# A change to a kernel

A Trainium2 kernel in raw Bass. Each change is traced through the code before it is run; then its result is given, and at the end why.

## The inputs

From the reference program:

~~~python
D_MODEL = 1024
BATCH = 1
SEQ = 256
DEPTH = 1
MEM_LEN = 256
EPS = 1e-5
NEG = -1e30
RET_HEADS = 4
RET_DK = 64
RET_DV = 128
RET_CHUNK = 128
MOBA_HEADS = 8
MOBA_HD = 64
MOBA_BLOCK = 256
MOBA_TOPK = 3
MOBA_QCHUNK = 32
MEM_HEADS = 4
MEM_HD = 128
N_BRANCH = 3
N_EXPERTS = 32
TOP_K = 4
D_FF = D_MODEL
SWIGLU_LIMIT = 7.0
SWIGLU_ALPHA = 1.702
MOE_BLOCK = 256
RET_Q = RET_HEADS * RET_DK
RET_V = RET_HEADS * RET_DV
MOBA_W = MOBA_HEADS * MOBA_HD
MEM_W = MEM_HEADS * MEM_HD
IN_SPLITS = (RET_Q, RET_Q, RET_V, RET_V, MOBA_W, MOBA_W, MOBA_W, MEM_W, N_BRANCH * D_MODEL)
D_IN = sum(IN_SPLITS)
SPLIT_POINTS = tuple(int(v) for v in np.cumsum(IN_SPLITS)[:-1])
kernel_name = "hybrid_retention_moba_memory_moe"
_drawn_inputs = setup_inputs
def setup_inputs(seed: int = 0) -> dict:
    key = jax.random.key(seed)
    ks = jax.random.split(key, 24)
    f32 = jnp.float32
    def nrm(k, shape, fan_in):
        return jax.random.normal(k, shape, f32) * (fan_in ** -0.5)
    def gain(k, shape):
        return 1.0 + 0.02 * jax.random.normal(k, shape, f32)
    L = DEPTH
    return {
        "x": jax.random.normal(ks[0], (BATCH, SEQ, D_MODEL), f32),
        "mem": jax.random.normal(ks[1], (BATCH, MEM_LEN, D_MODEL), f32),
        "g_mix": gain(ks[2], (L, D_MODEL)),
        "w_in": nrm(ks[3], (L, D_MODEL, D_IN), D_MODEL),
        "b_gate": 0.01 * jax.random.normal(ks[4], (L, N_BRANCH * D_MODEL), f32),
        "g_ret_out": gain(ks[5], (L, RET_DV)),
        "g_moba_q": gain(ks[6], (L, MOBA_HD)),
        "g_moba_k": gain(ks[7], (L, MOBA_HD)),
        "g_mem": gain(ks[8], (L, D_MODEL)),
        "w_mem_kv": nrm(ks[9], (L, D_MODEL, 2 * MEM_W), D_MODEL),
        "g_mem_q": gain(ks[10], (L, MEM_HD)),
        "g_mem_k": gain(ks[11], (L, MEM_HD)),
        "w_br_ret": nrm(ks[12], (L, RET_V, D_MODEL), RET_V),
        "w_br_moba": nrm(ks[13], (L, MOBA_W, D_MODEL), MOBA_W),
        "w_br_mem": nrm(ks[14], (L, MEM_W, D_MODEL), MEM_W),
        "w_out": nrm(ks[15], (L, D_MODEL, D_MODEL), D_MODEL),
        "g_ffn": gain(ks[16], (L, D_MODEL)),
        "w_router": nrm(ks[17], (L, D_MODEL, N_EXPERTS), D_MODEL),
        "b_router": 0.01 * jax.random.normal(ks[18], (L, N_EXPERTS), f32),
        "w_mlp1": nrm(ks[19], (L, N_EXPERTS, D_MODEL, 2 * D_FF), D_MODEL),
        "b_mlp1": 0.01 * jax.random.normal(ks[20], (L, N_EXPERTS, 2 * D_FF), f32),
        "w_mlp2": nrm(ks[21], (L, N_EXPERTS, D_FF, D_MODEL), D_FF),
        "b_mlp2": 0.01 * jax.random.normal(ks[22], (L, N_EXPERTS, D_MODEL), f32),
    }
def setup_inputs(seed=0):
    import zlib
    import numpy as np
    out = dict(_drawn_inputs(seed))
    spreads = {}
    factors = {'b_gate': 3.87,
     'g_moba_q': 11.473,
     'g_moba_k': 2.851,
     'g_mem': 4.56,
     'g_mem_q': 2.995,
     'g_mem_k': 2.812,
     'b_mlp1': 21.599,
     'b_mlp2': 24.789,
     'g_ret_out': 5.028,
     'b_router': 3.814,
     'g_ffn': 2.829}
    for name, (base, spread) in spreads.items():
        noise = np.random.default_rng([zlib.crc32(name.encode()), seed]).standard_normal(out[name].shape)
        drawn = base * np.exp(spread * noise) if base else spread * noise
        out[name] = __import__('jax').numpy.asarray(drawn.astype(out[name].dtype))
    for name, factor in factors.items():
        out[name] = (out[name] * factor).astype(out[name].dtype)
    return out
~~~

## The kernel

This version passes the check below. Parts that the changes do not touch are left out, as marked.

~~~python
import concourse.bass as bass
from concourse import mybir
from contextlib import ExitStack
F32 = mybir.dt.float32
F32R = mybir.dt.float32r
I32 = mybir.dt.int32
U32 = mybir.dt.uint32
ALU = mybir.AluOpType
ACT = mybir.ActivationFunctionType
AX = mybir.AxisListType
P = 128
S = 256
TT = S // P
D = 1024
KC = D // P
# ... lines 16 to 19 left out
NE = 32
TOPK = 4
FF2 = 2 * D
LIMIT, ALPHA = 7.0, 1.702
SL = 64
# ... lines 25 to 27 left out
GROUPS = [("rqk", KC), ("mq", KC), ("mk", KC), ("cq", KC), ("ck", KC), ("rv", KC), ("cv", KC), ("mv", KC), ("rg", KC)]
GROUPS += [(f"gate{i}", KC) for i in range(6)]
BRANCH_ORDER = [(n, br) for n in range(2) for br in ("moba", "ret", "mem")]
GROUPS += [(f"br_{br}{n}", 4) for n, br in BRANCH_ORDER]
GROUPS += [(f"out{n}", KC) for n in range(2)]
GI = {name: i for i, (name, _) in enumerate(GROUPS)}
W_IN_COL = {"rqk": 0, "rv": 512, "rg": 1024, "mq": 1536, "mk": 2048, "mv": 2560, "cq": 3072,
            **{f"gate{i}": 3584 + 512 * i for i in range(6)}}
UNITS = [(g, hk) for g, (_, kc) in enumerate(GROUPS) for hk in range(kc // 4)]
N_MIX = len(UNITS)
UNITS_DONE = [sum(1 for (gg, _) in UNITS if gg <= g) for g in range(len(GROUPS))]
MIX_RING = 4
NATIVE_GROUPS = ("rqk",)
# ... lines 41 to 43 left out
SPLIT_UNITS = [m for m, (g, _) in enumerate(UNITS) if GROUPS[g][0] not in NATIVE_GROUPS]
MIX_HL = 2
SPLIT_3 = SPLIT_UNITS.index(UNITS_DONE[GI["gate5"]])
HI_SLOT = [k % MIX_HL if k < SPLIT_3 else (0, 2, 1)[(k - SPLIT_3) % 3] for k in range(len(SPLIT_UNITS))]
HI_LAST = [max([i for i in range(k) if HI_SLOT[i] == HI_SLOT[k]], default=None) for k in range(len(SPLIT_UNITS))]
assert N_MIX % MIX_RING == 0 and HI_SLOT[SPLIT_3 - 1] == MIX_HL - 1
W1U, W2U = 4, 2
IU = W1U + W2U
LOOPED = NE - 2
LOADS = [("up", 0, u) for u in range(W1U)]
# ... lines 54 to 64 stand in the diff
HEADS = [("moba", h) for h in range(MOBA_H)] + [("mem", h) for h in range(MEM_H)]
NH = len(HEADS)
SLOTS = ["mv", "rg"] + [f"gate{i}" for i in range(6)]
def out_block(a):
    br, h = HEADS[a]
    return (br, h // 2) if br == "moba" else (br, h)
def schedule():
# ... lines 72 to 79 left out
               "mk": tasks(*[("qT", "mq", t) for t in tiles], ("ret_s", 0), ("ret_s", 1)),
               "cq": tasks(*[("qT", "mk", t) for t in tiles]),
               "ck": tasks(*[("qT", "cq", t) for t in tiles]),
               "rv": tasks(*[("qT", "ck", t) for t in tiles]),
# ... lines 84 to 110 left out
    for i, (n, br) in enumerate(BRANCH_ORDER):
# ... lines 112 to 114 left out
    steps += [("group", "out0")] + tasks(*[("yT", 1, t) for t in tiles]) + [("rest", "out0")]
    steps += [("split", rest.pop(0)), ("split", rest.pop(0)), ("half", "out0")]
    steps += [("group", "out1")] + tasks(*[("xT", t, 0) for t in tiles])
# ... lines 118 to 124 stand in the diff
LATE_DVE = {(LATE_END, END): LATE[3:]}
NORMS = ["x", "mem", "mq", "mk", "cq", "ck", "ret0", "ret1", "x2"]
SQUARES = [2, 2, 1, 1, 1, 1, 1, 1, 4]
# ... lines 128 to 133 left out
STEPS = schedule()
TASKS = {s[1:]: n for n, s in enumerate([s for s in STEPS if s[0] == "task"])}
N_TASKS = len(TASKS)
def host_constants():
# ... lines 138 to 147 left out
    alibi = np.zeros((P, 384))
# ... lines 149 to 166 left out
def build(nc, a, out):
    ctx = ExitStack()
    with ctx:
        def sem(name):
            return ctx.enter_context(nc.semaphore(name))
        def sb(name, shape, dt=F32, scope=ctx):
            return scope.enter_context(nc.sbuf_tensor(name, shape, dt))
# ... lines 174 to 185 stand in the diff
        first.close()
        hT = sb("hT", [P, KC, S])
        first = ExitStack()
        mTl = sb("mTl", [P, KC, S], F32R, scope=first)
        first.close()
        hx = sb("hx", [P, TT, D])
        first = ExitStack()
        mTh = sb("mTh", [P, KC, S], F32R, scope=first)
        first.close()
        mT = sb("mT", [P, KC, S])
        misc = sb("misc", [P, MISC])
        ident, before, ones, slotn = (misc[:, i * P:(i + 1) * P] for i in range(4))
# ... lines 198 to 203 left out
        gffn = sb("gffn", [P, D])
# ... lines 205 to 228 left out
        tabT = sb("tabT", [NE, 2, S])
        PG = sb("PG", [P, 2, TT, MAX_ITEMS])
        posi, gi = PG[:, 0, :, :], PG[:, 1, :, :]
# ... lines 232 to 257 stand in the diff
        sq = gates[:, 0, 0:D]
        rgs = mem[:, 1, :].rearrange("p (t n) -> p t n", t=TT)
        tmp = V["rv"]
        hTf = PTs[:, :].rearrange("p (k s) -> p k s", s=S)
        y = hx
# ... lines 263 to 293 stand in the diff
        banks = [PS[:, i * 512:(i + 1) * 512] for i in range(8)]
        pair = [PS[:, i * 1024:(i + 1) * 1024].rearrange("p (t n) -> p t n", t=TT) for i in range(2)]
        def bank(key):
# ... lines 297 to 302 stand in the diff
        memT_in = sem("memT_in")
        hTf_done, eps2_done, rx_sq_done = sem("hTf_done"), sem("eps2_done"), sem("rx_sq_done")
        norm_done = sem("norm_done")
        mem_in, const_in, table_in, bcast_in, b1_in, b2_in = (sem(n) for n in ("mem_in", "const_in", "table_in", "bcast_in", "b1_in", "b2_in"))
        unit_used = sem("unit_used")
        task_done = sem("task_done")
        pair_free = [sem(f"pair_free{i}") for i in range(2)]
        bank_read = [sem(f"bank_read{i}") for i in range(4)]
        sq_done, sd_done = sem("sq_done"), sem("sd_done")
# ... lines 312 to 317 left out
        y_done = sem("y_done")
        x2_done = sem("x2_done")
        silu_done = sem("silu_done")
        xt_done = sem("xt_done")
        lg_parts, lg_copied = sem("lg_parts"), sem("lg_copied")
        row0_done, logits_done = sem("row0_done"), sem("logits_done")
        late_done = sem("late_done")
# ... lines 325 to 332 left out
        b1h, b1l = sem("b1h"), sem("b1l")
        zeroed = sem("zeroed")
        up_used, down_used = sem("up_used"), sem("down_used")
# ... lines 336 to 343 left out
        sc_pe, sc_add = sem("sc_pe"), sem("sc_add")
# ... lines 345 to 349 left out
        def sigmoid_gate(act, i):
            act.wait_ge(pair_sem(f"gate{i}"), GI[f"gate{i}"] // 2 + 1)
            act.activation(gates[:, :, 512 * i:512 * i + 512], gates[:, :, 512 * i:512 * i + 512], ACT.Sigmoid).then_inc(sig_done, 1)
# ... lines 353 to 357 left out
        def late_in_sbuf(eng, key):
            n = LATE.index(key)
            eng.wait_ge(late_read[n % 2], n // 2 + 1)
        def late_bank(key):
            return banks[6 + LATE.index(key) % 2]
        def read_sem(key):
            return bank_read[TASKS[key] % 4]
        def pair_sem(g):
            return pair_free[GI[g] % 2]
# ... lines 367 to 378 stand in the diff
            late_in_sbuf(eng, ("off",))
            return eng.value_load(items[0:1, MAX_ITEMS:MAX_ITEMS + 1], min_val=0, max_val=MAX_ITEMS - NE - 1) + NE
        def mixer_source(g, hk):
# ... lines 382 to 386 left out
            elif name.startswith("br_"):
                w, c = a[{"ret": "w_br_ret", "moba": "w_br_moba", "mem": "w_br_mem"}[name[3:-1]]][0], 512 * int(name[-1])
            else:
                w, c = a["w_out"][0], 512 * int(name[-1])
            return w[512 * hk:512 * hk + 512, c:c + 512].rearrange("(k p) n -> p k n", p=P)
# ... lines 392 to 398 stand in the diff
                if m == 0:
                    sp.dma_start(gains[:, :], a["gains"]).then_inc(gains_in, 16)
                    for i, (k0, k1) in enumerate(PIECES):
                        sp.dma_start(xT[:, k0:k1, :], a["xT"][:, k0:k1, :]).then_inc(xT_in[i], 16)
                        for c0, c1, landed in FIRST_W[i]:
                            sp.dma_start(w[:, c0:c1, :], mixer_source(g, hk)[:, c0:c1, :]).then_inc(first_w[landed], 16)
                elif m == 1:
                    for c in range(2):
                        sp.dma_start(w[:, 2 * c:2 * c + 2, :], mixer_source(g, hk)[:, 2 * c:2 * c + 2, :]).then_inc(second_w[c], 16)
                else:
                    sp.dma_start(w, mixer_source(g, hk)).then_inc(raw_in[m % MIX_RING], 16)
                if m == 3:
                    sp.dma_start(misc[:, :], a["misc"]).then_inc(const_in, 16)
                    for t in range(TT):
                        sp.dma_start(X[:, t, :], a["x"][0, t * P:(t + 1) * P, :]).then_inc(x_half[t], 16)
                if m == 4:
# ... lines 415 to 463 stand in the diff
                    tile, landed, _ = weight_tile("down", j - 1, v)
                    load_w2(e, v, tile, landed)
            late_in_sbuf(sp, ("tab",))
            n_items = number_of_items(sp)
            with sp.Fori(LOOPED, n_items) as j:
                load_item(j)
            e = expert(n_items - 1)
            for v in range(W2U):
                kind, j, u = LOADS[len(LOADS) + v - SLOTS_N]
                sp.wait_ge(*((up_used, W1U * j + u + 1) if kind == "up" else (down_used, W2U * j + u + 1)))
                tile, landed, _ = last_down_tile(v)
                if v < W2U - 1:
                    load_w2(e, v, tile, landed)
                else:
                    for c, n, part_in in ((0, 2, landed), (2, 1, last_part[0]), (3, 1, last_part[1])):
                        rows = w2[e, 4 * v * P:(4 * v + 4) * P, :].rearrange("e (p k) n -> p (e k) n", k=4)
                        sp.dma_start(tile[:, c * D:(c + n) * D].rearrange("p (k n) -> p k n", k=n), rows[:, c:c + n, :]).then_inc(part_in, 16)
# ... lines 481 to 485 left out
        def _(pool):
# ... lines 487 to 499 left out
            pool.wait_ge(unit_used, 4)
            for i in range(7):
# ... lines 502 to 506 left out
                if i >= 2:
                    pool.wait_ge(pair_sem(f"gate{i - 2}"), GI[f"gate{i - 2}"] // 2 + 1)
                if i == 6:
                    continue
                pool.dma_start(bg[:, i % 2, :], a["b_gate"][0:1, 512 * i:512 * i + 512].to_broadcast([P, 512])).then_inc(bias_in[i % 2], 16)
# ... lines 512 to 518 stand in the diff
            pool.wait_ge(zeroed, 1)
            pool.memset(BL[:, :].bitcast(F32), 0.0).then_inc(zeroed, 1)
        @block.scalar
        def _(act):
            def roots(name, count, n):
                i = NORMS.index(name)
                act.wait_ge(sq_done, sum(SQUARES[:i + 1]))
                if SUMS[i]:
                    act.wait_ge(ss_done, sum(SUMS[:i + 1]))
                act.activation(stat[:, 1, 16 * i:16 * i + count], stat[:, 0, 16 * i:16 * i + count], ACT.Sqrt,
                               bias=eps, scale=1.0 / n).then_inc(sd_done, 1)
            def head_roots(name, heads, n):
                i, e = NORMS.index(name), TT * (name == "ck")
                act.wait_ge(sq_done, sum(SQUARES[:i + 1]))
                act.wait_ge(ss_done, sum(SUMS[:i + 1]))
                act.wait_ge(eps2_done, 1 + (name == "ck"))
# ... lines 535 to 561 left out
            for step in STEPS:
# ... lines 563 to 618 left out
                        act.wait_ge(pair_sem("rg"), GI["rg"] // 2 + 1)
# ... lines 620 to 623 left out
                else:
# ... lines 625 to 639 left out
                    elif kind == "pv":
                        br, c = key[1:]
                        act.wait_ge(task_done, TASKS[key] + 1)
                        act.activation(oTp[br][0][:, c, :], b[:, 0:S], ACT.Copy).then_inc(part_high, 1)
                    elif kind == "oT":
                        br, t = key[1:]
# ... lines 646 to 653 left out
                    elif kind == "xT":
                        t, kk = key[1:]
                        act.wait_ge(task_done, TASKS[key] + 1)
# ... lines 657 to 661 left out
                        if (t, kk) == (1, 1):
                            act.wait_ge(ss_done, sum(SUMS))
                            roots("x2", TT, D)
                            load_table(ACT.Exp, 2)
                    elif kind == "pos":
                        act.wait_ge(rout, RI["nv"])
                        for t in range(TT):
                            act.activation(e4[:, t, :], v8[:, t, 0:4], ACT.Exp, bias=nv[:, t:t + 1],
                                           accum_out=se[:, t:t + 1]).then_inc(rexp, 1)
# ... lines 671 to 682 stand in the diff
                    act.activation(sq[:, 0:512], X[:, t, 512 * n:512 * n + 512], ACT.Square,
                                   accum_out=stat[:, 1, 8 + TT * n + t:9 + TT * n + t]).then_inc(sq_done, 1)
            def gathered_rows(i):
                act.wait_ge(ga_pe, i + 1)
                act.activation(R[:, :], banks[3], ACT.Copy).then_inc(rows_act, 1)
            def output_rows(i):
                act.wait_ge(down_used, W2U * (i + 1))
                act.activation(Y[:, :], banks[2], ACT.Copy).then_inc(yc, 1)
            def scatter_matrix(i):
                act.wait_ge(st_pe, i + 1)
                act.activation(ST[:, :], banks[6][:, 0:S], ACT.Copy).then_inc(st_act, 1)
            def activations(j):
                act.wait_ge(tr_pe, j + 1)
                act.activation(AT[:, :, :].rearrange("p (h c) s -> p h c s", h=2),
                               banks[5].rearrange("p (c h s) -> p h c s", h=2, s=SL), ACT.Copy).then_inc(at, 1)
# ... lines 698 to 730 left out
        def _(dve):
# ... lines 732 to 755 left out
            def token_rows(t, n):
                half = slice(512 * n, 512 * n + 512)
# ... lines 758 to 773 left out
            for step in STEPS:
# ... lines 775 to 784 left out
                        .then_inc(rcp_done if HEADS[h][0] == "moba" else read_sem(("sc", h)), 1)
# ... lines 786 to 788 left out
                    linked(dve.tensor_tensor(V["rg"][:, :, :], V["rg"][:, :, :], rgs, ALU.mult), silu_done, 1)
                    dve.tensor_tensor(o_ret[:, :, :], o_ret[:, :, :], V["rg"][:, :, :], ALU.mult).then_inc(silu_done, 1)
                    continue
                if step[0] in ("group", "half"):
# ... lines 793 to 811 left out
                    if g in ("mq", "mk", "cq", "ck"):
                        i, hd = NORMS.index(g), (MOBA_HD if g[0] == "m" else MEM_HD)
                        heads = 512 // hd
# ... lines 815 to 838 left out
                    elif g.startswith("br_"):
                        n, br = int(g[-1]), g[3:-1]
                        gate = 2 * {"ret": 0, "moba": 1, "mem": 2}[br] + n
                        col = 512 * gate
                        half = slice(512 * n, 512 * n + 512)
# ... lines 844 to 847 left out
                        else:
                            linked(dve.tensor_tensor(tmp[:, :, :], P2, gates[:, :, col:col + 512], ALU.mult), free, GI[g] // 2 + 1)
                            k = 2 * n + (br == BRANCH_ORDER[-1][1]) + 1
                            if k % 2:
                                first = f"br_{BRANCH_ORDER[0][1]}{n}"
                                dve.wait_ge(pair_sem(first), GI[first] // 2 + 1)
                            linked(dve.tensor_tensor(y[:, :, half], y[:, :, half], tmp[:, :, :], ALU.add), y_done, k)
                    elif g.startswith("out"):
                        n = int(g[-1])
                        half = slice(512 * n, 512 * n + 512)
                        rows = {("half", "out0"): [0, 1], ("group", "out1"): [0], ("half", "out1"): [1]}.get(step, [])
                        for t in rows:
                            if n == 1 and t == 0:
                                dve.wait_ge(row0_done, 1)
                            else:
                                dve.wait_ge(unit_used, UNITS_DONE[GI[g]])
# ... lines 864 to 873 stand in the diff
                done = read_sem(key)
                blocks = b.rearrange("p (c s) -> p c s", s=P)
                if kind == "qT":
                    g, t = key[1:]
                    dst = qTs[g][:, :, t * P:(t + 1) * P]
                    dve.wait_ge(task_done, TASKS[key] + 1)
                    c = ("mq", "mk", "cq", "ck").index(g)
                    scale = {"mq": MOBA_HD ** -0.5, "cq": MEM_HD ** -0.5}.get(g, 1.0)
                    dve.tensor_scalar(dst, blocks, qgain[:, c:c + 1], scale, ALU.mult, ALU.mult).then_inc(done, 1)
                elif kind == "ret_s":
                    h = key[1]
                    dve.wait_ge(task_done, TASKS[key] + 1)
# ... lines 886 to 902 left out
                elif kind == "sc":
                    h = key[1]
                    hh, moba = HEADS[h][1], HEADS[h][0] == "moba"
# ... lines 906 to 923 left out
                elif kind == "pv":
                    br, c = key[1:]
# ... lines 926 to 1009 left out
            def add(i, q):
# ... lines 1011 to 1014 left out
            def late_task(key):
                kind, b, done = key[0], late_bank(key), late_read[LATE.index(key) % 2]
# ... lines 1017 to 1026 left out
                elif kind == "off":
                    dve.wait_ge(late_done, LATE.index(key) + 1)
                    linked(dve.tensor_copy(rt[:, 5:6], b[0:NE, 0:1]), rout, RI["off"])
# ... lines 1030 to 1040 left out
                    dve.tensor_scalar(selw[:, 1, NE:], selw[:, 1, NE:], -float(SL), None, ALU.mult).then_inc(rout, 1)
                    dve.tensor_copy(selw[:, 0, 0:NE], ident[0:NE, 0:NE]).then_inc(rout, 1)
                    dve.memset(selw[:, 1, 0:NE], 0.0).then_inc(rout, 1)
                elif kind == "tab":
                    dve.wait_ge(late_done, LATE.index(key) + 1)
                    m = MAX_ITEMS - NE
                    dve.tensor_copy(posi[:, :, NE:], b[:, 0:2 * m].rearrange("p (t j) -> p t j", t=TT)).then_inc(rout, 1)
                    dve.tensor_copy(gi[:, :, NE:], b[:, 2 * m:4 * m].rearrange("p (t j) -> p t j", t=TT)).then_inc(rout, 1)
# ... lines 1049 to 1058 stand in the diff
                    for q in range(4):
                        add(j - 2, q)
                dve.wait_ge(up_used, W1U * j + 1)
                if looped or j >= 1:
                    scatter_matrix(j - 1, SS)
# ... lines 1064 to 1068 left out
            def gated_unit(j):
                dve.wait_ge(up_used, W1U * (j + 1))
# ... lines 1071 to 1073 left out
                dve.scalar_tensor_tensor(lin, lin, 1.0, glu, ALU.add, ALU.mult).then_inc(swi, 1)
# ... lines 1075 to 1098 left out
        def _(pe):
# ... lines 1100 to 1106 left out
            for step in STEPS:
# ... lines 1108 to 1177 left out
                    pe.wait_ge(pair_sem("rqk"), 1)
# ... lines 1179 to 1187 left out
                    pe.wait_ge(pair_sem("rqk"), 1)
# ... lines 1189 to 1199 left out
                    pe.wait_ge(pair_sem("rv"), GI["rv"] // 2 + 1)
# ... lines 1201 to 1234 left out
                elif kind == "pv":
                    br, c = key[1:]
                    vg = "mv" if br == "moba" else "cv"
                    heads = [a for a in range(NH) if out_block(a) == (br, c)]
# ... lines 1239 to 1248 left out
                elif kind == "oT":
                    br, t = key[1:]
                    pe.wait_ge(silu_done, 2)
                    mm = transposes(lambda c: o_ret[:, t, c * P:(c + 1) * P])
                elif kind == "yT":
                    nn, t = key[1:]
# ... lines 1255 to 1287 left out
            def late_task(key):
# ... lines 1289 to 1303 left out
                elif kind == "tab":
# ... lines 1305 to 1307 left out
                    for t in range(TT):
                        rows = slice(t * P, (t + 1) * P)
                        pe.matmul(b[:, t * m:(t + 1) * m], tabT[:, 0, rows], selw[:, 0, NE:], start=True, stop=False)
                        pe.matmul(b[:, t * m:(t + 1) * m], ones[0:NE, :], selw[:, 1, NE:], start=False, stop=True)
# ... lines 1312 to 1321 stand in the diff
                for t in range(TT):
                    for n in range(2):
                        mm = pe.matmul(banks[3][n * SL:(n + 1) * SL, :], SG[:, t, :], hx[:, t, n * 512:(n + 1) * 512],
                                       start=(t == 0), stop=(t == 1))
                mm.then_inc(ga_pe, 1)
# ... lines 1327 to 1333 stand in the diff
                for n in halves:
                    pe.matmul(banks[n], BL[:, 0:2, :].rearrange("p a s -> p (a s)"), b1s[:, n * 512:(n + 1) * 512],
                              start=True, stop=False)
                    pe.matmul(banks[n], BL[:, 2:4, :].rearrange("p a s -> p (a s)"), b1s[:, D + n * 512:D + (n + 1) * 512],
                              start=False, stop=False)
            def up(j, u):
                tile, landed, count = weight_tile("up", j, u)
                pe.wait_ge(landed, count)
                for c in range(2):
                    for n in range(2):
                        for h in range(2):
                            cols = slice(c * FF2 + h * D + n * 512, c * FF2 + h * D + (n + 1) * 512)
# ... lines 1346 to 1362 stand in the diff
                for t in range(TT):
                    mm = pe.transpose(banks[6][:, t * P:(t + 1) * P], SS[:, t, :], ident)
                mm.then_inc(st_pe, 1)
            def act_transposes(j, out):
                pe.wait_ge(swi, 4 * (j + 1))
                for c in range(4):
                    mm = pe.transpose(out[:, c * P:(c + 1) * P], act_t[:, c:512:4], ident)
                mm.then_inc(tr_pe, 1)
            def scatter(i):
                pe.wait_ge(yc, i + 1)
                pe.wait_ge(st_act, i + 1)
# ... lines 1374 to 1380 stand in the diff
                pe.wait_ge(xg, j + 1)
                for u in range(W1U):
                    up(j, u)
# ... lines 1384 to 1387 left out
                gather(j + 1)
                if isinstance(j, int):
# ... lines 1390 to 1397 stand in the diff
                        down(j - 1, v)
                    scatter_transposes(j - 1)
                token_transposes(j + 1)
                act_transposes(j, banks[5])
# ... lines 1402 to 1404 left out
            pe.wait_ge(xt_done, 2 * TT)
# ... lines 1406 to 1410 left out
            pe.wait_ge(b1h, 1)
            pe.wait_ge(b1l, 1)
# ... lines 1413 to 1441 left out
            def scatter_last_but_one(quarters):
                for t, n in quarters:
                    rows = slice(n * SL, (n + 1) * SL)
                    pe.matmul(banks[LAST_BANK[t, n]], STL[rows, t * P:(t + 1) * P], Y[rows, :], start=(n == 1), stop=False)
            pe.wait_ge(at, j + 1)
            for v in range(W2U):
                tile, landed, count = last_down_tile(v)
# ... lines 1449 to 1451 left out
                    scatter_last_but_one(quarters[:2])
                pe.wait_ge(landed, count)
# ... lines 1454 to 1460 stand in the diff
            for t, n in quarters:
                rows = slice(n * SL, (n + 1) * SL)
                pe.matmul(banks[LAST_BANK[t, n]], STL[rows, S + t * P:S + (t + 1) * P], Y2[rows, :], start=False, stop=True)\
                    .then_inc(sc_pe, 1)
# ... lines 1465 to 1488 left out
~~~

## The check

Each version is built for the chip and then run in the instruction-level simulator with its race detector on. The run must end, and the outputs must be finite and agree with the reference within bounds. A version can fail by a data race, a semaphore race, a deadlock, NaN or inf, wrong values, a read of memory that it has not written, or a refusal by the build. The simulator fills memory that was never written with NaN and refuses most reads of bytes that still belong to an earlier tile.

## Change 1, to the kernel above

~~~diff
--- before.py
+++ after.py
@@ -54,11 +54,21 @@
 for _j in range(1, LOOPED + 1):
     LOADS += [("up", _j, u) for u in range(W1U)] + [("down", _j - 1, v) for v in range(W2U)]
 SLOTS_N = 8
+SINGLE_ITEMS = 4
+FIRST_ORDER = (7, 2, 0, 1, 3, 4, 5, 6)
+EXTRA = ("down", 0, 1)
 LAST_BANK = {(0, 0): 4, (0, 1): 3, (1, 0): 7, (1, 1): 5}
 SLOT = {load: n % SLOTS_N for n, load in enumerate(LOADS)}
-USE = {load: n // SLOTS_N for n, load in enumerate(LOADS)}
+def in_pairs(load):
+    return load[0] == "up" and load[1] >= SINGLE_ITEMS
+LANDED_AT, LANDED, loaded = {}, {}, [0] * SLOTS_N
+for _load in LOADS:
+    LANDED_AT[_load] = SLOT[_load] - _load[2] % 2 * in_pairs(_load)
+    loaded[SLOT[_load]] += not (_load == EXTRA or in_pairs(_load) and _load[2] % 2)
+    LANDED[_load] = loaded[LANDED_AT[_load]]
 LAST_DOWN = [(len(LOADS) + v) % SLOTS_N for v in range(W2U)]
 assert not set(LAST_DOWN) & {SLOT[load] for load in LOADS[-IU:]}
+assert all(SLOT[load] % 2 == load[2] % 2 for load in LOADS) and LOADS[SLOTS_N + 1] == EXTRA
 Q_GROUPS = ["rqk", "mq", "mk", "cq", "ck"]
 SCORE_COLS = [slice(0, P), slice(P, 384)]
 RQK_BANKS = (0, 1, 4, 5)
@@ -118,7 +128,8 @@
     steps += [("half", "out1")] + tasks(*[("xT", t, 1) for t in tiles]) + tasks(("pos",))
     assert not rest and sorted(s[1] for s in steps if s[0] == "split") == SPLIT_UNITS
     return steps
-LATE = [("cnt",), ("off",), ("tabT",), ("tab",)] + [("b2", t, n) for t in range(TT) for n in range(2)]
+LATE = [("cnt",), ("off",), ("tabT",), ("tab",)]
+B2_ITEM = 2
 END = IU
 LATE_END = 3
 LATE_PE = {(0, 0): LATE[1:3], (LATE_END, END): LATE[3:]}
@@ -174,12 +185,58 @@
         first = ExitStack()
         rest = [sb(f"rest{i}", [P, 2048], F32R, scope=first) for i in range(MIX_RING)]
         first.close()
-        raw_pair = [sb(f"raw{i}", [P, 4096]) for i in range(MIX_RING // 2)]
-        raw = [raw_pair[i // 2][:, 2048 * (i % 2):2048 * (i % 2) + 2048] for i in range(MIX_RING)]
+        raw_tile = sb("raw", [P, 8192])
+        raw = [raw_tile[:, 2048 * i:2048 * i + 2048] for i in range(MIX_RING)]
+        heads = ExitStack()
+        mix_hi = [sb(f"mix_hi{i}", [P, 2048], F32R, scope=heads) for i in range(MIX_HL)]
+        mix = ExitStack()
+        qTs = {g: sb(f"qT_{g}", [P, 4, S], scope=mix) for g in ("rqk", "mq", "mk")}
+        bg = sb("bg", [P, 2, 512], scope=mix)
+        qTs.update({g: sb(f"qT_{g}", [P, 4, S], scope=mix) for g in ("cq", "ck")})
+        mix.close()
+        mix = ExitStack()
+        oT_homes = {(br, p): sb(f"oT_{br}{p}", [P, 4, S], F32R, scope=mix)
+                    for br, p in (("moba", 0), ("ret", 0), ("unused", 0), ("ret", 1), ("mem", 0), ("mem", 1))}
+        mem = sb("mem", [P, TT, D], scope=mix)
+        V = {g: sb(f"V_{g}", [P, TT, 512], scope=mix) for g in ("rv", "cv", "mv", "rg")}
+        gates = sb("gates", [P, TT, 3 * D], scope=mix)
+        tq = [sb(f"tq{i}", [P, TT, 512], scope=mix) for i in range(2)]
+        PTs = sb("PTs", [P, 2048], scope=mix)
+        hTl = sb("hTl", [P, KC, S], F32R, scope=mix)
+        PT = [PTs[:, i * 512:(i + 1) * 512] for i in range(4)]
+        o_ret = sb("o_ret", [P, TT, 512], scope=mix)
+        b2_rows = sb("b2_rows", [P, D], scope=mix)
+        oT_homes["moba", 1] = sb("oT_moba1", [P, 4, S], F32R, scope=mix)
+        oTp = {br: [oT_homes[br, p] for p in range(2)] for br in ("moba", "ret", "mem")}
+        alibi = sb("alibi", [P, 384], scope=mix)
+        mix.close()
+        heads.close()
+        head_tile = sb("head_raw", [P, 8192])
         first = ExitStack()
-        mix_hi = [sb(f"mix_hi{i}", [P, 2048], F32R, scope=first) for i in range(MIX_HL)]
+        sb("branch_values", [P, 4096 + 2048], scope=first)
+        mix_hi.append(sb(f"mix_hi{MIX_HL}", [P, 2048], F32R, scope=first))
         first.close()
-        hi_pair = sb("hi_raw", [P, 2 * 2048])
+        value_tile = sb("value_raw", [P, 8192])
+        first = ExitStack()
+        sb("gates_kept", [P, 6144], scope=first)
+        b1raw = sb("b1raw", [P, 2048], scope=first)[0:64, :]
+        first.close()
+        gate_tile = sb("gate_raw", [P, 8192])
+        b1s = sb("b1s", [P, FF2], F32R)
+        XG = sb("XG", [P, KC, SL])
+        AT = sb("AT", [P, KC, SL])
+        Y = sb("Y", [P, 512])
+        R = sb("R", [P, 512])
+        SG = sb("SG", [P, TT, SL])
+        SS = sb("SS", [P, TT, 2 * SL])
+        ST = sb("ST", [P, S])
+        BL = sb("BL", [P, 4, SL], F32R)
+        ends = sb("ends", [P, 128 + D + D + 384])
+        b2s = ends[0:NE, 128:128 + D]
+        SS2 = ends[:, 0:256].rearrange("p (t s) -> p t s", t=TT)
+        STL = ends[:, 256:768]
+        AT2 = ends[:, 768:1280].rearrange("p (k s) -> p k s", s=SL)
+        Y2 = ends[:, 1280:1792]
         X = sb("X", [P, TT, D])
         first = ExitStack()
         hTh = sb("hTh", [P, KC, S], F32R, scope=first)
@@ -232,26 +289,6 @@
         posm, G = posi[:, :, 0:NE], gi[:, :, 0:NE]
         bsel = sb("bsel", [64, MAX_ITEMS])
         items = sb("items", [1, MAX_ITEMS + 2], I32)
-        mix = ExitStack()
-        qTs = {g: sb(f"qT_{g}", [P, 4, S], scope=mix) for g in Q_GROUPS}
-        bg = sb("bg", [P, 2, 512], scope=mix)
-        mix.close()
-        mix = ExitStack()
-        oT_homes = {(br, p): sb(f"oT_{br}{p}", [P, 4, S], F32R, scope=mix)
-                    for br, p in (("moba", 0), ("ret", 0), ("unused", 0), ("mem", 0), ("mem", 1), ("ret", 1))}
-        mem = sb("mem", [P, TT, D], scope=mix)
-        V = {g: sb(f"V_{g}", [P, TT, 512], scope=mix) for g in ("rv", "cv", "mv", "rg")}
-        gates = sb("gates", [P, TT, 3 * D], scope=mix)
-        tq = [sb(f"tq{i}", [P, TT, 512], scope=mix) for i in range(2)]
-        PTs = sb("PTs", [P, 2048], scope=mix)
-        hTl = sb("hTl", [P, KC, S], F32R, scope=mix)
-        PT = [PTs[:, i * 512:(i + 1) * 512] for i in range(4)]
-        o_ret = sb("o_ret", [P, TT, 512], scope=mix)
-        oT_homes["moba", 1] = sb("oT_moba1", [P, 4, S], F32R, scope=mix)
-        oTp = {br: [oT_homes[br, p] for p in range(2)] for br in ("moba", "ret", "mem")}
-        b2_rows = sb("b2_rows", [P, D], scope=mix)
-        alibi = sb("alibi", [P, 384], scope=mix)
-        mix.close()
         probs = [hx[:, i // 2, (i % 2) * 512:(i % 2) * 512 + 512] for i in range(4)]
         decay = gates[:, 1, 3 * D - RET_H * 384:3 * D]
         retS = [PT[i][:, 0:384] for i in range(2)]
@@ -263,31 +300,10 @@
         xT = hx[:, :, :].rearrange("p t (k s) -> p (t k) s", s=S)
         memT = gates[:, 0, D:3 * D].rearrange("p (k s) -> p k s", s=S)
         warm_tile = tq[1][:, 0, 0:P]
-        b2s = b2_rows[0:NE, :]
-        b1raw = PTs[0:64, :]
-        merge_pair = [sb(f"merge_raw{i}", [P, 4096]) for i in range(2)]
-        first = ExitStack()
-        sb("branch_values", [P, 2048], scope=first)
-        mix_hi.append(sb(f"mix_hi{MIX_HL}", [P, 2048], F32R, scope=first))
-        first.close()
-        value_pair = sb("value_raw", [P, 4096])
-        XG = sb("XG", [P, KC, SL])
-        AT = sb("AT", [P, KC, SL])
-        Y = sb("Y", [P, 512])
-        R = sb("R", [P, 512])
-        gate_pair = sb("gate_raw", [P, 4096])
-        b1s = sb("b1s", [P, FF2], F32R)
-        prob_pair = sb("prob_raw", [P, 4096])
-        SG = sb("SG", [P, TT, SL])
-        SS = sb("SS", [P, TT, 2 * SL])
-        ST = sb("ST", [P, S])
-        BL = sb("BL", [P, 4, SL], F32R)
-        ends = sb("b2_and_alibi", [P, 2048 + 1536 - 128 - 4 * 256 + 128])
-        SS2 = ends[:, 0:256].rearrange("p (t s) -> p t s", t=TT)
-        STL = ends[:, 256:768]
-        AT2 = ends[:, 768:1280].rearrange("p (k s) -> p k s", s=SL)
-        Y2 = ends[:, 1280:1792]
-        ring = merge_pair + [gate_pair, raw_pair[0], value_pair, raw_pair[1], hi_pair, prob_pair]
+        pairs = [gate_tile, value_tile, raw_tile, head_tile]
+        ring = [pairs[i // 2][:, 4096 * (i % 2):4096 * (i % 2) + 4096] for i in range(SLOTS_N)]
+        mT_rows = mT[:, :, :].rearrange("p k s -> p (k s)")
+        extra = [ends[:, 128 + D:128 + 2 * D], mT_rows[:, 0:D], mT_rows[:, D:2 * D], gffn[:, :]]
         hview = hT[:, :, :].rearrange("p k s -> p (k s)")
         glu, lin, sig, act_t = (hview[:, i * 512:(i + 1) * 512] for i in range(4))
         PS = ctx.enter_context(nc.psum_tensor("PS", [P, 4096], F32))
@@ -297,6 +313,7 @@
             return banks[4 + TASKS[key] % 4]
         raw_in = [sem(f"raw_in{i}") for i in range(MIX_RING)]
         ring_in = [sem(f"ring_in{i}") for i in range(SLOTS_N)]
+        extra_in = sem("extra_in")
         x_half = [sem(f"x_half{t}") for t in range(TT)]
         xT_in = [sem(f"xT_in{i}") for i in range(len(PIECES))]
         first_w, second_w = [sem(f"first_w{i}") for i in range(3)], [sem(f"second_w{i}") for i in range(2)]
@@ -367,12 +384,11 @@
         def weight_tile(kind, j, u):
             if isinstance(j, int):
                 load = (kind, j, u)
-                return ring[SLOT[load]], ring_in[SLOT[load]], 16 * (USE[load] + 1)
+                return ring[SLOT[load]], ring_in[LANDED_AT[load]], 16 * LANDED[load]
             load = (kind, LOOPED if kind == "up" else LOOPED - 1, u)
-            return ring[SLOT[load]], ring_in[SLOT[load]], 16 * j + 16 * (USE[load] + 1 - load[1])
+            return ring[SLOT[load]], ring_in[LANDED_AT[load]], 16 * j + 16 * (LANDED[load] - load[1])
         def last_down_tile(v):
-            n = len(LOADS) + v
-            return ring[LAST_DOWN[v]], ring_in[LAST_DOWN[v]], 16 * (n // SLOTS_N + 1)
+            return ring[LAST_DOWN[v]], ring_in[LAST_DOWN[v]], 16 * (loaded[LAST_DOWN[v]] + 1)
         def scatter_bank(t, n):
             return banks[(7, 3, 2, 6)[2 * t + n]]
         def number_of_items(eng):
@@ -392,7 +408,38 @@
         block = ctx.enter_context(nc.Block())
         @block.sync
         def _(sp):
+            w1, w2 = a["w_mlp1"][0], a["w_mlp2"][0]
+            def load_w1_half(e, u, tile, landed):
+                rows = w1[e, 512 * (u // 2):512 * (u // 2) + 512, :].rearrange("(p k) n -> p k n", k=4)
+                sp.dma_start(tile.rearrange("p (k n) -> p k n", k=2), rows[:, 2 * (u % 2):2 * (u % 2) + 2, :]).then_inc(landed, 16)
+            def load_w1_pair(e, u, pair, landed):
+                sp.dma_start(pair[:, :], w1[e, 256 * u:256 * u + 512, :].rearrange("e (p k) n -> p (e k n)", k=4)).then_inc(landed, 16)
+            def load_w2(e, v, tile, landed):
+                sp.dma_start(tile, w2[e, 4 * v * P:(4 * v + 4) * P, :].rearrange("e (p k) n -> p (e k n)", k=4)).then_inc(landed, 16)
+            def first_round(slot):
+                if slot == 7:
+                    sp.wait_ge(unit_used, UNITS_DONE[GI["br_ret1"]])
+                elif slot == 2:
+                    sp.wait_ge(unit_used, UNITS_DONE[GI["br_mem1"]])
+                    sp.wait_ge(silu_done, 2)
+                elif slot == 0:
+                    sp.wait_ge(y_done, 4)
+                elif slot == 1:
+                    sp.wait_ge(b1l, 1)
+                elif slot == 3:
+                    sp.wait_ge(unit_used, max(m for m in SPLIT_UNITS if HI_SLOT[SPLIT_UNITS.index(m)] == MIX_HL) + 1)
+                elif slot == 4:
+                    sp.wait_ge(unit_used, N_MIX - 2)
+                else:
+                    sp.wait_ge(unit_used, N_MIX)
+                kind, j, u = LOADS[slot]
+                load_w1_half(j, u, ring[slot], ring_in[slot])
             for m, (g, hk) in enumerate(UNITS):
+                if m == N_MIX - 1:
+                    first_round(FIRST_ORDER[0])
+                if m == UNITS_DONE[GI["gate0"]]:
+                    for half in range(2):
+                        sp.dma_start(b1raw[32 * half:32 * half + 32, :], a["b_mlp1"][0]).then_inc(b1_in, 16)
                 if m >= MIX_RING:
                     sp.wait_ge(unit_used, m - MIX_RING + 1)
                 w = raw[m % MIX_RING][:, :].rearrange("p (k n) -> p k n", k=4)
@@ -415,49 +462,40 @@
                     sp.dma_start(mem[:, :, :], a["mem"].rearrange("o (t p) d -> p (o t) d", p=P)).then_inc(mem_in, 16)
                 if m == 5:
                     sp.dma_start(memT, a["memT"]).then_inc(memT_in, 16)
-            w1, w2 = a["w_mlp1"][0], a["w_mlp2"][0]
-            def mixer_left(slot):
-                if slot <= 1:
-                    sp.wait_ge(unit_used, UNITS_DONE[GI["out0"] - 1])
-                    sp.wait_ge(silu_done, 2)
-                elif slot == 2:
-                    sp.wait_ge(y_done, 4)
-                elif slot == 3:
-                    sp.wait_ge(unit_used, N_MIX - 2)
-                elif slot == 4:
-                    sp.wait_ge(y_done, 4)
-                    sp.wait_ge(unit_used, max(m for m in SPLIT_UNITS if HI_SLOT[SPLIT_UNITS.index(m)] == MIX_HL) + 1)
+            for slot in FIRST_ORDER[1:]:
+                first_round(slot)
+            rows = w2[EXTRA[1], 4 * EXTRA[2] * P:4 * (EXTRA[2] + 1) * P, :].rearrange("(p k) n -> p k n", k=4)
+            sp.dma_start(extra[0], rows[:, 0, :]).then_inc(extra_in, 16)
+            sp.wait_ge(lg_parts, 1)
+            sp.dma_start(mT_rows.rearrange("p (k n) -> p k n", k=2), rows[:, 1:3, :]).then_inc(extra_in, 16)
+            sp.wait_ge(xt_done, 2 * TT)
+            sp.dma_start(extra[3], rows[:, 3, :]).then_inc(extra_in, 16)
+            def slot_used(n):
+                kind, j, u = LOADS[n]
+                if kind == "up":
+                    sp.wait_ge(up_used, W1U * j + u + 1)
                 else:
-                    sp.wait_ge(unit_used, N_MIX)
-                    sp.wait_ge(b1l, 1)
-            def slot_free(n):
-                if n < SLOTS_N:
-                    mixer_left(n)
-                else:
-                    kind, j, u = LOADS[n - SLOTS_N]
-                    if kind == "up":
-                        sp.wait_ge(up_used, W1U * j + u + 1)
-                    else:
-                        sp.wait_ge(down_used, W2U * j + u + 1)
-            def load_w1(e, u, tile, landed):
-                sp.dma_start(tile[:, :], w1[e, 2 * u * P:(2 * u + 2) * P, :].rearrange("e (p k) n -> p (e k n)", k=2)).then_inc(landed, 16)
-            def load_w2(e, v, tile, landed):
-                sp.dma_start(tile[:, :], w2[e, 4 * v * P:(4 * v + 4) * P, :].rearrange("e (p k) n -> p (e k n)", k=4)).then_inc(landed, 16)
-            for n, (kind, j, u) in enumerate(LOADS[:-IU]):
-                slot_free(n)
+                    sp.wait_ge(down_used, W2U * j + u + 1)
+            for n, load in enumerate(LOADS[:-IU]):
+                kind, j, u = load
+                if n < SLOTS_N or load == EXTRA or in_pairs(load) and u % 2:
+                    continue
+                slot_used(n - SLOTS_N + in_pairs(load))
                 tile, landed, _ = weight_tile(kind, j, u)
-                if kind == "up":
-                    load_w1(slice(j, j + 1), u, tile, landed)
+                if in_pairs(load):
+                    load_w1_pair(slice(j, j + 1), u, pairs[SLOT[load] // 2], landed)
+                elif kind == "up":
+                    load_w1_half(j, u, tile, landed)
                 else:
                     load_w2(slice(j, j + 1), u, tile, landed)
             def expert(j):
                 return bass.ds(sp.value_load(items[0:1, bass.ds(j, 1)], min_val=0, max_val=NE - 1), 1)
             def load_item(j):
                 e = expert(j)
-                for u in range(W1U):
-                    sp.wait_ge(up_used, W1U * (j - 1) + u + 1)
-                    tile, landed, _ = weight_tile("up", j, u)
-                    load_w1(e, u, tile, landed)
+                for u in (0, 2):
+                    sp.wait_ge(up_used, W1U * (j - 1) + u + 2)
+                    _, landed, _ = weight_tile("up", j, u)
+                    load_w1_pair(e, u, pairs[SLOT["up", LOOPED, u] // 2], landed)
                 e = expert(j - 1)
                 for v in range(W2U):
                     sp.wait_ge(down_used, W2U * (j - 2) + v + 1)
@@ -512,7 +550,10 @@
             pool.wait_ge(pair_sem("gate5"), GI["gate5"] // 2 + 1)
             pool.dma_start(b2s, a["b_mlp2"][0]).then_inc(b2_in, 16)
             pool.dma_start(bsel[:, 0:NE], a["misc"][0:64, 4 * P + 64:4 * P + 64 + NE]).then_inc(b2_in, 16)
+            pool.wait_ge(task_done, TASKS[("pv",) + out_block(NH - 1)] + 1)
             pool.memset(b1s[64:P, :].bitcast(F32), 0.0).then_inc(zeroed, 1)
+            pool.wait_ge(b1h, 1)
+            pool.tensor_tensor(b1s[32:64, :], b1raw[32:64, :], b1s[32:64, :].bitcast(F32), ALU.subtract).then_inc(b1l, 1)
             pool.wait_ge(silu_done, 2)
             pool.wait_ge(y_done, 4)
             pool.wait_ge(b1l, 1)
@@ -671,12 +712,10 @@
                         load_table(ACT.Sigmoid, 3)
                 if step == ("group", "br_moba0"):
                     act.wait_ge(task_done, TASKS[("pv",) + out_block(NH - 1)] + 1)
-                    for half in range(2):
-                        act.dma_start(b1raw[32 * half:32 * half + 32, :], a["b_mlp1"][0]).then_inc(b1_in, 16)
+                    act.wait_ge(b1_in, 32)
+                    act.activation(b1s[0:64, :], b1raw, ACT.Copy).then_inc(b1h, 1)
                 if step == ("group", "br_mem1"):
                     load_table(ACT.Sqrt, 1)
-                    act.wait_ge(b1_in, 32)
-                    act.activation(b1s[0:64, :], b1raw, ACT.Copy).then_inc(b1h, 1)
                 for n, t in {("half", "out0"): [(0, 0), (0, 1)], ("group", "out1"): [(1, 0)], ("task", "xT", 0, 1): [(1, 1)]}.get(step, []):
                     act.wait_ge(x2_done, TT * n + t + 1)
                     act.wait_ge(sq_done, sum(SQUARES[:-1]) + TT * n + t)
@@ -864,10 +903,6 @@
                             dve.tensor_tensor(X[:, t, half], X[:, t, half], P2[:, t, :], ALU.add).then_inc(x2_done, 1)
                             if n == 0:
                                 token_rows(t, n)
-                        if step == ("half", "out0"):
-                            dve.wait_ge(b1h, 1)
-                            dve.tensor_tensor(b1s[32:64, :], b1raw[32:64, :], b1s[32:64, :].bitcast(F32), ALU.subtract)\
-                                .then_inc(b1l, 1)
                     continue
                 key = step[1:]
                 kind, b = key[0], bank(key)
@@ -1049,10 +1084,6 @@
                     dve.tensor_copy(bsel[:, NE:], b[0:64, 4 * m:5 * m]).then_inc(rout, 1)
                     dve.tensor_copy(items[0:1, 0:NE], iota32[0:1, :]).then_inc(rout, 1)
                     dve.tensor_copy(items[0:1, NE:MAX_ITEMS], b[0:1, 5 * m:6 * m]).then_inc(done, 1)
-                elif kind == "b2":
-                    t, n = key[1:]
-                    dve.wait_ge(late_done, LATE.index(key) + 1)
-                    dve.tensor_tensor(X[:, t, 512 * n:512 * n + 512], X[:, t, 512 * n:512 * n + 512], b, ALU.add).then_inc(done, 1)
             def body(j):
                 looped = not isinstance(j, int)
                 if looped or j >= 2:
@@ -1312,10 +1343,6 @@
                         pe.matmul(b[:, (2 + t) * m:(3 + t) * m], tabT[:, 1, rows], selw[:, 0, NE:], start=True, stop=True)
                     pe.matmul(b[0:64, 4 * m:5 * m], twice, selw[:, 0, NE:], start=True, stop=True)
                     mm = pe.matmul(b[0:1, 5 * m:6 * m], iotap[0:NE, :], selw[:, 0, NE:], start=True, stop=True)
-                elif kind == "b2":
-                    t, nn = key[1:]
-                    pe.wait_ge(b2_in, 32)
-                    mm = pe.matmul(b, tabT[:, 1, t * P:(t + 1) * P], b2s[:, nn * 512:nn * 512 + 512], start=True, stop=True)
                 mm.then_inc(late_done, 1)
             def gather(i):
                 pe.wait_ge(sg_done, 3 * i + 2)
@@ -1327,7 +1354,7 @@
             def token_transposes(i):
                 pe.wait_ge(rows_act, i + 1)
                 for c in range(4):
-                    mm = pe.transpose(banks[4][:, c * P:(c + 1) * P], R[:, 2 * P * (c // 2) + c % 2:2 * P * (c // 2 + 1):2], ident)
+                    mm = pe.transpose(banks[4][:, c * P:(c + 1) * P], R[:, c:512:4], ident)
                 mm.then_inc(xt_pe, 1)
             def biases(i, halves=(0, 1)):
                 pe.wait_ge(sg_done, 3 * (i + 1))
@@ -1346,17 +1373,19 @@
                             mm = pe.matmul(PS[h * SL:(h + 1) * SL, n * 512:(n + 1) * 512], XG[:, 2 * u + c, :], tile[:, cols],
                                            start=False, stop=(u == W1U - 1 and c == 1))
                 mm.then_inc(up_used, 1)
-            def down_products(tile, parts, out, v, c):
+            def down_products(rows, parts, out, v, c):
                 for n in range(2):
-                    mm = pe.matmul(out[n * SL:(n + 1) * SL, :], parts[:, 4 * v + c, :],
-                                   tile[:, c * D + n * 512:c * D + (n + 1) * 512],
+                    mm = pe.matmul(out[n * SL:(n + 1) * SL, :], parts[:, 4 * v + c, :], rows[:, n * 512:(n + 1) * 512],
                                    start=(v == 0 and c == 0), stop=(v == W2U - 1 and c == 3))
                 return mm
             def down(j, v):
                 tile, landed, count = weight_tile("down", j, v)
+                rows = [tile[:, c * D:(c + 1) * D] for c in range(4)]
+                if isinstance(j, int) and ("down", j, v) == EXTRA:
+                    rows, landed, count = extra, extra_in, 16 * 3
                 pe.wait_ge(landed, count)
                 for c in range(4):
-                    mm = down_products(tile, AT, banks[2], v, c)
+                    mm = down_products(rows[c], AT, banks[2], v, c)
                 mm.then_inc(down_used, 1)
             def scatter_transposes(i):
                 pe.wait_ge(ss_mat, 2 * (i + 1))
@@ -1374,7 +1403,11 @@
                 for t in range(TT):
                     for n in range(2):
                         rows = slice(n * SL, (n + 1) * SL)
-                        pe.matmul(scatter_bank(t, n), ST[rows, t * P:(t + 1) * P], Y[rows, :], start=True, stop=True).then_inc(sc_pe, 1)
+                        with_b2 = isinstance(i, int) and i - B2_ITEM == 2 * t + n
+                        if with_b2:
+                            pe.wait_ge(b2_in, 32)
+                            pe.matmul(scatter_bank(t, n), tabT[:, 1, t * P:(t + 1) * P], b2s[:, n * 512:n * 512 + 512], start=True, stop=False)
+                        pe.matmul(scatter_bank(t, n), ST[rows, t * P:(t + 1) * P], Y[rows, :], start=not with_b2, stop=True).then_inc(sc_pe, 1)
             def body(j):
                 looped = not isinstance(j, int) or j >= 2
                 later = looped or j >= 1
@@ -1390,8 +1423,7 @@
                     for key in LATE_PE.get((j, END), []):
                         late_task(key)
                     if j == LATE_END:
-                        for key in LATE[-2:]:
-                            late_in_sbuf(pe, key)
+                        late_in_sbuf(pe, LATE[-1])
                 if later:
                     pe.wait_ge(at, j)
                     for v in range(W2U):
@@ -1454,7 +1486,7 @@
                 for c in range(4):
                     if v == W2U - 1 and c >= 2:
                         pe.wait_ge(last_part[c - 2], 16)
-                    mm = down_products(tile, AT2, banks[0], v, c)
+                    mm = down_products(tile[:, c * D:(c + 1) * D], AT2, banks[0], v, c)
                 mm.then_inc(down_used, 1)
             scatter_last_but_one(quarters[2:])
             pe.wait_ge(yc, j + 1)
~~~

### Trace

1. Hunks in order.
 - Load tables: `LANDED_AT`, `LANDED`, `loaded` replace `USE`; up loads of items from 4 on land in pairs; `EXTRA` = ("down", 0, 1).
 - `LATE` loses its four b2 tasks; `B2_ITEM = 2`.
 - SBUF layout: mixer buffers move, with four 8192-wide tiles laid over them.
 - `b2s`, `b1raw` and `ring` are renamed onto new storage; `extra` and `extra_in` are new.
 - `weight_tile` and `last_down_tile` counts change.
 - SP: `first_round`, an earlier b1 load, the extra loads, the pair loads.
 - Pool: a wait, plus the b1 low-part subtract taken from DVE. ACT: the b1 copy moves earlier and its DMAs go.
 - PE: transposes use step 4, `down` takes row lists, `scatter` gains a b2 matmul.

2. Load numbering. `up 0` is 0..3; for j>=1 `up j` is 4+6(j-1)+u, and `down j-1` follows at +4, +5. The length is 184, so `LAST_DOWN` = [0, 1]; the last six loads, 178..183, use slots 2..7, so the first assert holds. `LOADS[9]` = ("down", 0, 1) = EXTRA, and every unit starts at an even index, so the parity assert holds.

3. Counts. The first pair is n=22 (up 4, u=0), slots 6,7. `slot_used(n - SLOTS_N + in_pairs(load))` gives 15, which is `down 1 1`. Load 14 is the same pair of units and earlier in PE order, so both halves are free. Unit 1 waits on `ring_in[6]`, and `loaded` skips the odd one. For slot 1, n=1 gives 1, EXTRA adds nothing, and n=17 (up 3, u=1) gives 2. Issued DMAs and counts agree.

4. Is a later increment on a shared pair semaphore able to satisfy the odd unit's wait too early? The next load in the even slot waits for the even unit, and PE had already met the same count before that unit. The value was met by the pair's own DMA, so this closes.

5. Loop, j=30. Up 30 goes to slots 2,3 (last used by down 27) and 4,5 (up 29, u 0 and 1). Waits are `up_used` 118 and 120; PE does up 29 after down 27. Down 29 in slots 6,7 follows up 29 u 2,3; `down_used` 57 and 58 come later in body 29. For j=31 the same slots wait for 122 and 124, the ends of the up 30 pairs. The formula `16 * j + 16 * (LANDED[load] - load[1])` adds one landing per trip. The last down in slots 0,1 waits for down 28 and counts `loaded+1`. This closes.

6. Layout, in elements from the start of `heads`.
 - mix_hi0/1 0..4095; oT moba0, ret0, unused, ret1 4096..8191; mem0, mem1 8192..10239; mem to 12287; V to 16383.
 - gates to 22527; tq to 24575; PTs to 26623; hTl to 28671; o_ret to 29695; b2_rows to 30719; oT_moba1 to 31743; alibi to 32127.
 - Over them: head_tile 0..8191, value_tile to 16383, gate_tile to 24575, b1s = PTs, XG/AT/Y/R = hTl, SG/SS/ST/BL 28672..29567, ends 29568..32127.
 - `b2s` is exactly b2_rows, `b1raw` exactly tq0 and tq1, `extra[0]` exactly oT_moba1. bg still shares storage with ret1, cq with mem0, ck with mem1, as before.
 The total is 32128 against 4096+28160 before, so space does not grow.

7. First round: does any load land on live mixer data? N_MIX is 40.
 - Slot 7 covers the moba0, ret0 and ret1 outputs; `unit_used` 35 covers br_ret1, after br_moba1.
 - Slot 2 covers mem0, mem1 and mem; it waits for br_mem1 (36) and `silu_done` 2, which covers the read of `rgs`.
 - Slot 0 (gates) waits for `y_done` 4. Slot 1 holds the rest of gates and b1raw: `b1l`, after slot 0's wait on the same queue.
 - Slot 3 contains `tmp`, covered by y_done, and mix_hi2, covered by its unit.
 - Slot 4 is raw 0,1, units 36 and 37, `unit_used` 38. Slots 5 and 6 wait for 40.
 All close.

8. b1 load at m=20, before that unit's own wait; the last wait passed was `unit_used` 16. Is tq still live? `("qT", "ck", t)` sits in the rv tasks. Sixteen units means mv's matmuls are done, and PE issues them after the rv tasks. The PE reads of ck's rows should thus be past. Whether the retention norms use tq is in lines left out.

9. b1s on PTs. ACT waits for the last pv task and `b1_in` 32, then copies; Pool waits for the same task before its memset of 64:P. Pool's subtract waits for `b1h`, stays in partitions 32..63 and has SBUF operands only, legal for GPSIMD as the Trainium skill's PSUM page restricts it. The preceding memset touches other partitions, so the missing barrier between Q7 cores does not matter. PE waits for `b1l`. Whether the builder accepts Pool as writer of float32r is not printed; the Trainium skill does not say.

10. Extra tile. Three DMAs on `extra_in`, one wait for 48: the full total, so no partial count is mistaken. `extra[0]` is loaded after unit 40, with br_moba long done. mT is taken after `lg_parts` 1 and gffn after `xt_done` 4; their last readers are in left-out lines, though PE's own `pe.wait_ge(xt_done, 2 * TT)` suggests the token rows are finished by then. Rows 512..1023 with k=4 match `rows[c]`. AT2 and Y2 overlay `extra[0]` only for the last item, long after down 0 on PE.

11. Transposes. `R[:, c:512:4]` puts feature 512n+4p+c in chunk 4n+c. Unit u reads chunks 2u and 2u+1, and its half of w1 holds rows 512(u//2)+4p+2(u%2)+c. These agree for both pair and half loads.

12. b2 in scatter: items 2, 3, 4, 5 add quarters (0,0), (0,1), (1,0), (1,1), once each. tabT is copied in an earlier late task and `late_in_sbuf(pe, LATE[-1])` stands in body 3 after `gather(j + 1)`; the scatter call is left out, but scatter(2) needs `yc` 3, hence down 2, which PE issues in body 3 only after that wait.

13. Row tiles: b2 contracts partitions 0..31, while for n=1 ST uses 64..127, both into one bank. The Trainium skill's PSUM page warns that different row tiles must not reach a bank together, measured within one tiling mode. Here the modes differ (32 and 64 rows). That measurement does not cover two modes, and nothing printed shows that the check flags them. It stays as a risk.

14. Removed late tasks: `late_read[1]` for `tab` (index 3) still reaches 2, and `LATE[-1]` is tab, so bank 7 is free before scatter. Bank 6's tabT is read before tab's product needs it. No wait is left hanging. SP's `lg_parts` wait precedes only loads that logits do not need, so no cycle forms.

15. Weighing. No certain fault appears. The riskiest new accesses are slot 7's early overwrite, closed by `sp.wait_ge(unit_used, UNITS_DONE[GI["br_ret1"]])`, and the mT load behind `lg_parts`, whose reader is out of view. Next come the mixed row tiles and Pool's float32r write. The forecast is a pass, with a race as the main alternative.

Verdict before the run: it passes the check (chance of passing: 70 in 100).

### Result

The version failed with a data race.

~~~text
RaceCondition: Single-core race (core 0)
WRITE(gates) without proper synchronization with prior op WRITE(gate_raw) that updates ring_in0 to 16, but this WRITE only waited on ring_in0 >= 0. The prior op is SDMA packets on HWDGE queue of SP (qSPDynamicHW) engines 0,1,2,3,4,5,6,7,8,9,10,11,12,13,14,15 (#56 on engine 0).
Prior Instruction I-148 :  SP DMACopy wait:S[y_done]>=4 out=[dt.float32@gate_raw_set:[[8192, 128], [1, 4096]]] in=[dt.float32@in_w_mlp1_set:[[8192, 128], [1, 4096]]] queue=qSPDynamicHW mode=Copy oob_is_err=True cce_op=AluOpType.bypass single_packet=False ant_dge_precooked=True  update:S[ring_in0]+=16
Current Instruction I-912 : ACT Activation wait:S[sq_done]>=10 out=[dt.float32@gates_set:[[6144, 128], [1, 512]], dt.float32@stat_set+152:[[432, 128], [1, 1]]] in=[dt.float32@X_set:[[2048, 128], [1, 512]], 0, 1, 0] func=ActivationFunctionType.Square  update:S[sq_done]++1
~~~

## Trying a fix

The message pairs I-148, SP's load of `gate_raw` after `y_done` 4 with an update of `ring_in0` to 16, with I-912, ACT's 512-column `ACT.Square` output in `gates`, waiting on `sq_done` 10. `sq = gates[:, 0, 0:D]` starts `gates`; the new layout puts that start, element 16384 of the mixer region, at the start of `gate_tile`, slot 0. The x2 squares follow `x2_done`, later than `y_done` 4, and await no weight load. Formerly `gates` and `XG` both began at element 12288, so this discarded output lay on `XG`, outside every weight tile. The new SBUF layout hunk set it off. A repair can give this output storage outside the ring. `XG`, exactly 512 columns over the start of `hTl`, restores the old overlap; delaying slot 0 would hold back the early load. No other printed late scratch shows the slip.

~~~diff
--- before.py
+++ after.py
@@ -720,5 +720,5 @@
                     act.wait_ge(x2_done, TT * n + t + 1)
                     act.wait_ge(sq_done, sum(SQUARES[:-1]) + TT * n + t)
-                    act.activation(sq[:, 0:512], X[:, t, 512 * n:512 * n + 512], ACT.Square,
+                    act.activation(XG[:, :, :].rearrange("p k s -> p (k s)"), X[:, t, 512 * n:512 * n + 512], ACT.Square,
                                    accum_out=stat[:, 1, 8 + TT * n + t:9 + TT * n + t]).then_inc(sq_done, 1)
             def gathered_rows(i):
~~~

The squares leave slot 0, and no weight load covers `XG`. `x2_done` follows the output products on PE, which likely come after every read of `hTl`; the first write of `XG` depends on the normalised rows, as before. Space and semaphore counts stay unchanged. The risk is a fault that the first hid: the last reader of `mT` behind `lg_parts` 1, the reader of `gffn`, or the bias product in `scatter`. A pass is more likely than not. Chance of passing: 70 in 100.

The patched version failed with a data race.

~~~text
RaceCondition: Single-core race (core 0)
WRITE(XG) without proper synchronization with prior op READ(hTl) which is PE instruction #1071, but this WRITE is only synchronized with PE instructions through #1068.
Prior Instruction I-3099 :  PE Matmult out=[dt.float32@PS_set:[[4096, 128], [1, 512]]] in=[dt.float32r@mix_hi1_set:[[2048, 128], [1, 512]], dt.float32r@hTl_set:[[2048, 128], [1, 128]]] start_tensor_calc=False stop_tensor_calc=False tile_size=(128, 128) tile_position=(0, 0) 
Current Instruction I-912 : ACT Activation wait:S[sq_done]>=10 out=[dt.float32@XG_set:[[512, 128], [1, 512]], dt.float32@stat_set+152:[[432, 128], [1, 1]]] in=[dt.float32@X_set:[[2048, 128], [1, 512]], 0, 1, 0] func=ActivationFunctionType.Square  update:S[sq_done]++1
~~~

### A second try, on top of the first

The first race is gone: the square no longer writes slot 0. The first patch fell short: the storage it chose is live. I-912 now writes 512 columns of `XG`, elements 26624 to 27135, the first 512 of `hTl`. Prior I-3099, PE #1071, reads `hTl` with `mix_hi1`, while ACT is synchronised with PE only through #1068. `x2_done` for n = 0 follows DVE's wait for out0's units, so #1071 likely belongs to out1, whose products still read `hTl`. The repair needs storage that out1 does not read and no ring load covers. `o_ret[:, 0, :]`, elements 28672 to 29183, fits: the transposes after `silu_done` 2 precede out0 on PE, `BL` starts at 29312, and `SG`, `SS` and `ST` above it likely receive only routing results.

~~~diff
--- before.py
+++ after.py
@@ -720,5 +720,5 @@
                     act.wait_ge(x2_done, TT * n + t + 1)
                     act.wait_ge(sq_done, sum(SQUARES[:-1]) + TT * n + t)
-                    act.activation(XG[:, :, :].rearrange("p k s -> p (k s)"), X[:, t, 512 * n:512 * n + 512], ACT.Square,
+                    act.activation(o_ret[:, 0, :], X[:, t, 512 * n:512 * n + 512], ACT.Square,
                                    accum_out=stat[:, 1, 8 + TT * n + t:9 + TT * n + t]).then_inc(sq_done, 1)
             def gathered_rows(i):
~~~

`o_ret` has had its last reader on PE before out0, which `x2_done` covers. Its first 512 columns miss the ring, `b1s`, the zeroed `BL`, `b2s` and `extra[0]`, and the scatter and gather tables above them should follow the roots of x2. No count or space total moves. The risk is a fault further on: an early write of `SG` in left-out lines, the `mT` or `gffn` load, or the bias product. A pass is likelier than not. Chance of passing: 74 in 100.

The patched version passed the check.

The run confirms that nothing the check sees conflicts with squares in `o_ret[:, 0, :]`; the patched version was not run on a chip. The patch cures the fault and adds no wait: every early load of the change stays. The first forecast, that the output products "likely come after every read of `hTl`", guessed at left-out lines and was false. The second try's order of the transposes and of the first writes to `SG`, `SS` and `ST` also rests on left-out lines.

## Why change 1 failed

The rule, from the first message: a write into bytes that an earlier DMA wrote must be ordered after that DMA's completion, by a wait of its own or through another ordered step. Before the change, the 512 columns that the squares fill lay on `XG`, clear of every ring tile.

The second rule: a write needs a wait that covers the last read of its bytes on another engine. `HI_SLOT` gives `mix_hi1` to unit 38, the first of out1, so out1 still reads `hTl`. The old layout kept `hTl`, at 22528 to 24575 of its stack, apart from both `gates` and `XG`.

A chip could be harmed by the first fault (not run): squares written after the load's bytes land replace first-expert weights, and the Trainium skill's architecture page says that engines synchronize only through semaphores.

The trace in hindsight. Step 7 went wrong: "Slot 0 (gates) waits for `y_done` 4" was closed without the alias `sq = gates[:, 0, 0:D]`, which is printed. The kernel listing prints its use, `act.activation(sq[:, 0:512], X[:, t, 512 * n:512 * n + 512], ACT.Square,`, behind the `x2_done` wait in the diff's context. Step 6 had computed that `gates` starts with the tile; listing its aliases would have given the collision. Step 7's "All close." is false for the same reason, and step 15's forecast of a pass fell with it. Step 6 also put XG on `hTl`, the overlap that the first patch ran into.

Step 6 misadds the old space: the old stack was 4096 + 28032 = 32128, equal to the new one, not 4096 + 28160. Step 15 ranked slot 7 and the mT load as the riskiest; neither is a pair reported. The mixed row tiles of step 13 remain in the patched version, since neither patch touches `scatter`; the simulator's pass settles nothing about the chip.

To carry over. When a layout change puts a DMA target over a buffer, list every alias of that buffer, including throwaway outputs of accumulating activations, and check that the load's wait covers the last read or write through each one. Before such an output is moved, find the last reader and the next writer of its new bytes in the new layout, not the old one.
